# A change to a kernel

A Trainium2 kernel in raw Bass. Each change is traced through the code before it is run; then its result is given, and at the end why.

## The inputs

From the reference program:

~~~python
D_MODEL = 1024
BATCH = 1
SEQ = 512
DEPTH = 2
N_EVEN = (DEPTH + 1) // 2
N_ODD = DEPTH // 2
RMS_EPS = 1e-6
ROPE_THETA = 10000.0
Q_BLOCK = 128
GRID_W = 64
D_FF = 2816
A_HEADS = 4
A_DH = 64
A_QK = A_HEADS * 2 * A_DH
A_V = A_HEADS * 2 * A_DH
B_HEADS = 8
B_DH = 64
B_W = B_HEADS * B_DH
NA_ROWS = 8
NA_COLS = 16
C_WIDTH = 512
C_BLOCKS = 8
C_BW = C_WIDTH // C_BLOCKS
CONV_W = 4
RG_C = 8.0
D_HEADS = 8
D_NOPE = 64
D_ROPE = 32
D_VDIM = 64
D_Q_RANK = 256
D_KV_RANK = 128
EVEN_IN = 2 * A_QK + A_V + 3 * B_W
EVEN_MIX = A_V + B_W
ODD_IN = 2 * C_WIDTH + D_Q_RANK + D_KV_RANK + D_ROPE
ODD_MIX = C_WIDTH + D_HEADS * D_VDIM
kernel_name = "hybrid_diff_na_rglru_mla_encoder"
~~~

The reference program's inputs, by name, type and shape:

~~~text
x: float32 [1, 512, 1024]
ffn1_norm: float32 [2, 1024]
ffn1_wg: float32 [2, 1024, 2816]
ffn1_wu: float32 [2, 1024, 2816]
ffn1_wd: float32 [2, 2816, 1024]
mix_norm: float32 [2, 1024]
ffn2_norm: float32 [2, 1024]
ffn2_wg: float32 [2, 1024, 2816]
ffn2_wu: float32 [2, 1024, 2816]
ffn2_wd: float32 [2, 2816, 1024]
final_norm: float32 [1024]
ev_w_in: float32 [1, 1024, 3072]
ev_w_out: float32 [1, 1024, 1024]
diff_lam: float32 [1, 4, 64]
diff_subln: float32 [1, 128]
na_rpb: float32 [1, 8, 15, 31]
od_w_in: float32 [1, 1024, 1440]
od_w_out: float32 [1, 1024, 1024]
conv_w: float32 [1, 4, 512]
conv_b: float32 [1, 512]
rg_wa: float32 [1, 2, 8, 64, 64]
rg_ba: float32 [1, 2, 512]
rg_wx: float32 [1, 2, 8, 64, 64]
rg_bx: float32 [1, 2, 512]
rg_lam: float32 [1, 2, 512]
mla_gq: float32 [1, 256]
mla_gkv: float32 [1, 128]
mla_wuq: float32 [1, 256, 768]
mla_wukv: float32 [1, 128, 1024]
~~~

## The kernel

This version passes the check below. Parts that the changes do not touch are left out, as marked.

~~~python
from contextlib import ExitStack
import numpy as np
import concourse.bass as bass
from concourse import mybir
ACT = mybir.ActivationFunctionType
ALU = mybir.AluOpType
AX = mybir.AxisListType.X
F32 = mybir.dt.float32
F32R = mybir.dt.float32r
P = 128
SEQ, D, FF = 512, 1024, 2816
KD = D // P
TT = SEQ // P
NF = FF // P
PAIRS = NF // 2
UNIT = 2048
EPS = 1e-6
GRID_R, GRID_C = 8, 64
WIN = 32
WSTART = (0, 8, 24, 32)
# ... lines 21 to 29 left out
NS = 3
RP = PAIRS - NS
HALF = SEQ // 2
# ... lines 33 to 35 left out
STEPS = ((0, A11, B11), (0, A12, B21), (0, S2, S2), (0, S3, S3), (0, S1, S1), (0, S4, B22), (1, A11, B11),
         (0, A22, S4), (1, S2, S2), (1, A12, B21), (1, S1, S1), (1, S3, S3), (1, S4, B22), (1, A22, S4))
N_STEP = len(STEPS)
def build_trunk(nc, xT, units, gains, consts, colvec, lamvec, rpb, ident_d, perm_d, rope_a, rope_d, masks_d, out):
    ctx = ExitStack()
    with ctx:
        def sem(name):
            return ctx.enter_context(nc.semaphore(name))
# ... lines 44 to 51 stand in the diff
        rB = sb("rB", [P, SEQ])
        sqt = sb("sqt", [P, 2, SEQ])
        std = sqt[:, 0, :]
        acc = sb("acc", [P, SEQ])
# ... lines 56 to 59 left out
        small = sb("small", [P, 88])
# ... lines 61 to 111 left out
        bTl = sb("bTl", [P, 2, 3, 2 * P], F32R, even_mem)
        bm = sb("bm", [P, 2, 8, 8, WIN], F32, even_mem)
# ... lines 114 to 158 stand in the diff
        C_M8, C_P8 = 64, 72
        C_TMP = 12
        recs = small[:, 80:88]
        V_CW, V_CB, V_BA, V_BX, V_LAM, V_GQ, V_GKV, V_SUB = 0, 16, 20, 28, 36, 44, 46, 47
        def col(c, n=1):
            return small[:, c:c + n]
# ... lines 165 to 172 left out
        w_lo = sem("w_lo")
        w_hi_part = sem("w_hi_part")
        w_lo_part = sem("w_lo_part")
        w_half = sem("w_half")
# ... lines 177 to 203 left out
        def split_hi(act, c, p=0, n=UNIT):
            act.wait_ge(raw_in[c % 2], 16 * p + 16 * (c // 2 + 1))
            if c >= 2:
                act.wait_ge(w_half, 4 * p + 2 * (c - 1))
            nc.scalar.activation(wh[:, c % 2, 0:n], raw[:, c % 2, 0:n], ACT.Copy).then_inc(w_hi, 1)
        def split_lo(dve, c, p=0, n=UNIT):
            dve.wait_ge(w_hi, 2 * p + c + 1)
            nc.vector.tensor_tensor(wl[:, c % 2, 0:n], raw[:, c % 2, 0:n], wh[:, c % 2, 0:n].bitcast(F32),
                                    ALU.subtract).then_inc(w_lo, 1)
# ... lines 213 to 232 left out
        def three(dst, lh, ll, rh, rl, first, last, onto=False):
            nc.tensor.matmul(dst, lh, rh, start=first, stop=False, skip_group_check=onto)
            nc.tensor.matmul(dst, lh, rl, start=False, stop=False, skip_group_check=onto)
            return nc.tensor.matmul(dst, ll, rh, start=False, stop=last, skip_group_check=onto)
        def block_T(pe, dst, c, m, width=P, step=256, nt=KD, m_step=P):
# ... lines 238 to 256 left out
        def finish_dve(dve, n, scale, last_unit, held=KD, split=None):
# ... lines 258 to 453 left out
        def prods_act(act, f, B, r, r_next, c_down=None):
# ... lines 455 to 469 left out
        def prods_dve(dve, f, B, r, r_next, c_down=None):
# ... lines 471 to 519 left out
        def a_tile(i, k2, j=0):
# ... lines 521 to 703 left out
        odd_in = sem("odd_in")
        in_read = sem("in_read")
# ... lines 706 to 710 left out
        sig_done = sem("sig_done")
        th_done = sem("th_done")
# ... lines 713 to 719 stand in the diff
        iu_done = sem("iu_done")
        bt_done = sem("bt_done")
        h_done = sem("h_done")
        hs_done = sem("hs_done")
        gelu_done = sem("gelu_done")
        oc_done = sem("oc_done")
        omix_hi = sem("omix_hi")
        omix_lo = sem("omix_lo")
        csq_done = sem("csq_done")
        csq_sum = sem("csq_sum")
        cs_done = sem("cs_done")
        cstd_done = sem("cstd_done")
        crs_done = sem("crs_done")
# ... lines 733 to 754 stand in the diff
        SM = {n: sem("m_" + n) for n in STEP_SEMS + ("o",)}
        n_norm = sem("n_norm")
# ... lines 757 to 1163 left out
        def mla_step(i):
            h, q0 = i // 2, 2 * P * (i % 2)
# ... lines 1166 to 1193 stand in the diff
                        if z >= 3:
                            pe.wait_ge(SM["lo"], z - 2)
                        for k in range(TT):
# ... lines 1197 to 1202 stand in the diff
                    pe.wait_ge(SM["lo"], 2 * j + 2)
                    if j:
                        pe.wait_ge(SM["o"], j)
                    for k in range(TT):
                        mm = three(ps[:, 3, 0:2 * P], vdh[:, k, hp * P:(hp + 1) * P], vdl[:, k, hp * P:(hp + 1) * P],
                                   dTh[:, j % 2, k, :], dTl[:, j % 2, k, :], k == 0, k == TT - 1)
# ... lines 1209 to 1215 stand in the diff
                act.wait_ge(SM["turned"], 2 * (i - 1))
            for t in range(2):
                c = 2 * (i % 2) + t
                nc.scalar.activation(eD[:, i % 2, t, :], ps[:, mla_bank(i) + t, :], ACT.Exp, bias=col(C_NMX + c),
                                     accum_out=col(C_SUM + c)).then_inc(SM["exp"], 1)
        def mla_act(act):
            for i in range(20):
                j = i - 4
# ... lines 1224 to 1230 stand in the diff
                    if j >= 2:
                        act.wait_ge(SM["pv"], j - 1)
                    for t in range(2):
                        z = 2 * j + t
                        act.wait_ge(SM["turned"], z + 1)
                        nc.scalar.activation(dTh[:, j % 2, :, t * P:(t + 1) * P],
                                             ps[:, z % 3, :].rearrange("p (k q) -> p k q", k=TT),
                                             ACT.Copy).then_inc(SM["hi"], 1)
                if 1 <= i < 16:
# ... lines 1240 to 1245 stand in the diff
            nc.vector.tensor_reduce(col(C_NMX + b, 2), ps[:, mla_bank(i):mla_bank(i) + 2, :], AX, ALU.max,
                                    negate=True).then_inc(SM["max"], 1)
        def mla_dve(dve):
            for i in range(18):
# ... lines 1250 to 1259 left out
                if j >= 0:
                    for t in range(2):
                        z = 2 * j + t
                        dve.wait_ge(SM["hi"], z + 1)
                        nc.vector.tensor_tensor(dTl[:, j % 2, :, t * P:(t + 1) * P],
# ... lines 1265 to 1272 stand in the diff
                    rec = recs[:, 2 * (j % 2) + t:2 * (j % 2) + t + 1]
                    nc.gpsimd.tensor_tensor(eD[:, j % 2, t, :], eD[:, j % 2, t, :], rec.broadcast_to([P, SEQ]),
# ... lines 1275 to 1300 stand in the diff
            for dst, src in ((cosA, rope_a[0:P, :]), (sinA, rope_a[P:2 * P, :]), (permA, perm_d[:, 0:P])):
                act.dma_start(dst[:, :], src).then_inc(even_in, 16)
            act.dma_start(lamb, lamvec.partition_broadcast(P)).then_inc(even_in, 16)
        def even_load_bias(sp):
            sp.wait_ge(ssum_done, 2)
            sp.dma_start(mask, masks_d.rearrange("p (m c) -> p m c", m=3)).then_inc(mask_in, 16)
            for h in range(8):
                for j in range(8):
                    src = bass.AP(tensor=rpb.tensor, offset=960 * h + 64 * j, ap=[[1, 16], [64, 8], [1, 48]])
# ... lines 1310 to 1516 left out
        def qa_dve(dve, i):
# ... lines 1518 to 1525 left out
            hi, lo = (t_[:, i % 4, :] for t_ in ((qah, qal) if i < 4 else (kah, kal)))
# ... lines 1527 to 1536 left out
            na_pool(pool)
            finish_pool(pool, 2)
# ... lines 1539 to 1547 stand in the diff
            if i >= 4:
                pe.wait_ge(in_read, i - 3)
            if i in (8, 9):
                pe.wait_ge(cstd_done, i - 7)
            block_T(pe, ps[0:rows, i % 4, :], c, m, width=rows).then_inc(w_half, 1)
        def odd_pe(pe):
            pe.wait_ge(w_lo, BO + 1)
# ... lines 1555 to 1566 left out
            for g in range(8):
# ... lines 1568 to 1572 left out
                for kind in range(2):
# ... lines 1574 to 1577 left out
                        mm.then_inc(gate_done, 1)
                    else:
# ... lines 1580 to 1622 stand in the diff
                nc.scalar.activation(uh[:, k, :], u32[:, k, :], ACT.Copy).then_inc(u_hi, 1)
            split_hi(act, BO + 1)
# ... lines 1625 to 1639 left out
            for z, n in enumerate((256, 128)):
                act.wait_ge(cs_done, 2)
                nc.scalar.activation(sqt[:, z, :], ps[:, z, :], ACT.Sqrt, bias=col(C_EPS),
                                     scale=1.0 / n).then_inc(cstd_done, 1)
            u_hi_act(3)
            for g in range(8):
                c, d = g // 2, g % 2
                for kind in range(2):
                    act.wait_ge(gate_done, 2 * g + kind + 1) if (g, kind) != (7, 1) else                         act.wait_ge(w_half, 2 * (U_GATE + 1))
                    dst = (ra, iu)[kind][:, g, :]
                    nc.scalar.activation(dst, ps[:, 4 + 2 * (g % 2) + kind, :], ACT.Sigmoid,
                                         bias=vec((V_BA, V_BX)[kind] + 4 * d + c)).then_inc(sig_done, 1)
            split_hi(act, U_GATE + 2)
            for g in range(8):
                c, d = g // 2, g % 2
                act.wait_ge(sig_done, 2 * g + 1)
                nc.scalar.activation(th[:, g, :], ra[:, g, :], ACT.Tanh, scale=col(C_P8 + 4 * d + c)).then_inc(th_done, 1)
            for g in range(8):
# ... lines 1658 to 1716 stand in the diff
                dst = (xcp[:, i, 1:SEQ + 1] if i < 4 else cq[:, i - 4, :] if i < 7 else kpe[:, :] if i == 7
                       else gc[:, i - 8, :])
                dve.wait_ge(w_half, 2 * c + m + 1)
                nc.vector.tensor_tensor(dst, ps[0:rows, i % 4, :], rB[0:rows, :], ALU.mult).then_inc(in_read, 1)
# ... lines 1721 to 1750 left out
            for k in range(3):
                dve.wait_ge(cqn_done, k + 1)
                nc.vector.tensor_copy(cqh[:, k, :], cq[:, k, :]).then_inc(cq_hi, 1)
            for k in range(3):
                dve.wait_ge(cq_hi, k + 1)
                nc.vector.tensor_tensor(cql[:, k, :], cq[:, k, :], cqh[:, k, :].bitcast(F32),
                                        ALU.subtract).then_inc(cq_lo, 1)
            split_lo(dve, U_GATE + 2)
# ... lines 1759 to 1839 stand in the diff
            dve.wait_ge(in_read, k + 1)
            dve.wait_ge(pad_done, 2)
            for j in range(4):
# ... lines 1843 to 1845 left out
                else:
                    dve.wait_ge(u_done, 4 * k + j)
                    ins = nc.vector.scalar_tensor_tensor(u32[:, k, :], xcp[:, k, j:j + SEQ], vec(V_CW + 4 * j + k),
                                                         u32[:, k, :], ALU.mult, ALU.add)
# ... lines 1850 to 1885 stand in the diff
        @block.sync
        def _(sp):
# ... lines 1888 to 1907 left out
        def _(pool):
# ... lines 1909 to 1967 left out
def unit_cols(w, width=256):
    k, n = w.shape
    return w.reshape(k // P, P, n // width, width).transpose(2, 1, 0, 3).reshape(-1, (k // P) * width)
def unit_rows(w):
    n, d = w.shape
    return w.reshape(n // 256, 2, P, d).transpose(0, 2, 1, 3).reshape(-1, 2 * d)
def unit_quarters(w):
    return w.reshape(2, 4, P, 2, 512).transpose(0, 3, 2, 1, 4).reshape(-1, UNIT)
def padded(a):
    return np.concatenate([a, np.zeros((a.shape[0], UNIT - a.shape[1]), a.dtype)], axis=1)
# ... lines 1978 to 1985 left out
def rope_rows(dim, rows, first):
    inv = (1.0 / (np.float32(10000.0) ** (np.arange(0, dim, 2, dtype=np.float32) / np.float32(dim)))).astype(np.float32)
    ang = (inv[:, None] * np.arange(SEQ, dtype=np.float32)[None, :]).astype(np.float32)
    reps = 2 * (rows - first) // dim
    c, s = (np.concatenate([f] + [g(ang).astype(np.float32)] * reps) for f, g in
            ((np.ones((first, SEQ), np.float32), np.cos), (np.zeros((first, SEQ), np.float32), np.sin)))
    return np.concatenate([c, s])
def rope_perm(dim, rows, first):
    m = np.zeros((rows, rows), np.float32)
    for r in range(first, rows):
        if (r - first) % dim < dim // 2:
            m[r + dim // 2, r] = -1.0
        else:
            m[r - dim // 2, r] = 1.0
    return m
def window_masks():
    m = np.full((3, 16, 8, WIN), NEG, np.float32)
    for k, t in ((0, 0), (1, 1), (2, 3)):
        for c in range(16):
            lo = min(max(16 * t + c - 8, 0), GRID_C - 16) - WSTART[t]
            m[k, c, :, lo:lo + 16] = 0.0
    return m.transpose(1, 2, 0, 3).reshape(P, 3 * WIN)
def kernel(**inputs):
# ... lines 2009 to 2011 left out
    ev, od = i["ev_w_in"][0], i["od_w_in"][0]
    parts = []
    parts += ffn_units(i["ffn1_wg"][0], i["ffn1_wu"][0], i["ffn1_wd"][0])
# ... lines 2015 to 2030 stand in the diff
    norms = [i["ffn1_norm"][0], i["mix_norm"][0], i["ffn2_norm"][0], i["ffn1_norm"][1], i["mix_norm"][1],
             i["ffn2_norm"][1], i["final_norm"]]
    taps = np.concatenate([channels(i["conv_w"][0, j]) for j in range(4)], axis=1)
    colvec = np.concatenate([taps, channels(i["conv_b"][0]), channels(i["rg_ba"][0].reshape(-1)),
                             channels(i["rg_bx"][0].reshape(-1)), channels(i["rg_lam"][0].reshape(-1)),
                             channels(i["mla_gq"][0]), channels(i["mla_gkv"][0]), channels(i["diff_subln"][0])], axis=1)
# ... lines 2037 to 2051 stand in the diff
    args = [nc.dram_tensor("in_" + k, v.shape, mybir.dt.from_np(v.dtype), kind="ExternalInput").ap() for k, v in arrays.items()]
    args.append(nc.dram_tensor("outT", (D, SEQ), F32, kind="ExternalOutput").ap())
# ... lines 2054 to 2056 left out
~~~

## The check

Each version is built for the chip and then run in the instruction-level simulator with its race detector on. The run must end, and the outputs must be finite and agree with the reference within bounds. A version can fail by a data race, a semaphore race, a deadlock, NaN or inf, wrong values, a read of memory that it has not written, or a refusal by the build. The simulator fills memory that was never written with NaN and refuses most reads of bytes that still belong to an earlier tile.

## Change 1, to the kernel above

~~~diff
--- before.py
+++ after.py
@@ -44,8 +44,11 @@
         def sb(name, shape, dt=F32, stack=ctx):
             return stack.enter_context(nc.sbuf_tensor(name, shape, dt))
         x = sb("x", [P, KD, SEQ])
-        xgh = sb("xgh", [P, KD, SEQ], F32R)
-        xgl = sb("xgl", [P, KD, SEQ], F32R)
+        xg_mem = ExitStack()
+        xgh = sb("xgh", [P, KD, SEQ], F32R, xg_mem)
+        xgl = sb("xgl", [P, KD, SEQ], F32R, xg_mem)
+        xg_mem.close()
+        xg32 = sb("xg32", [P, 2 * KD, SEQ])
         raw = sb("raw", [P, 2, UNIT])
         wh = sb("wh", [P, 2, UNIT], F32R)
         wl = sb("wl", [P, 2, UNIT], F32R)
@@ -114,45 +117,52 @@
         sB = sqt[:, :, :].rearrange("p s (h k) -> p s h k", h=2)
         even_mem.close()
         odd_mem = ExitStack()
-        cosD = sb("cosD", [96, SEQ], F32, odd_mem)
-        sinD = sb("sinD", [96, SEQ], F32, odd_mem)
-        permD = sb("permD", [96, 96], F32, odd_mem)
-        cq_mem = ExitStack()
-        cq = sb("cq", [P, 3, SEQ], F32, cq_mem)
-        cqh = sb("cqh", [P, 3, SEQ], F32R, cq_mem)
-        cql = sb("cql", [P, 3, SEQ], F32R, cq_mem)
-        kpe = sb("kpe", [96, SEQ], F32, cq_mem)
-        cq_mem.close()
-        eD = sb("eD", [P, 2, 2, SEQ], F32, odd_mem)
-        oD = sb("oD", [P, 4, SEQ], F32, odd_mem)
-        dT_mem = ExitStack()
-        dTh = sb("dTh", [P, 2, TT, 2 * P], F32R, dT_mem)
-        dTl = sb("dTl", [P, 2, TT, 2 * P], F32R, dT_mem)
-        dT_mem.close()
-        rest = sb("rest", [P, 1024], F32, odd_mem)
+        ra = sb("ra", [P, 8, SEQ], F32, odd_mem)
+        gc = sb("gc", [P, 4, SEQ], F32, odd_mem)
+        rg_mem = ExitStack()
         u_mem = ExitStack()
         uh = sb("uh", [P, 4, SEQ], F32R, u_mem)
         ul = sb("ul", [P, 4, SEQ], F32R, u_mem)
         u_mem.close()
-        rg_mem = ExitStack()
         th = sb("th", [P, 8, SEQ], F32, rg_mem)
+        iu = sb("iu", [P, 8, SEQ], F32, rg_mem)
+        u32 = sb("u32", [P, 4, SEQ], F32, rg_mem)
         xcp = sb("xcp", [P, 4, SEQ + 3], F32, rg_mem)
-        gc = sb("gc", [P, 4, SEQ], F32, rg_mem)
-        u32 = sb("u32", [P, 4, SEQ], F32, rg_mem)
-        ra = sb("ra", [P, 8, SEQ], F32, rg_mem)
-        iu = sb("iu", [P, 8, SEQ], F32, rg_mem)
         rg_mem.close()
-        qd32 = sb("qd32", [96, 2, SEQ], F32, odd_mem)
-        qdc = sb("qdc", [96, 2, SEQ], F32, odd_mem)
-        qds = sb("qds", [96, 2, SEQ], F32, odd_mem)
-        qdh = sb("qdh", [96, 8, SEQ], F32R, odd_mem)
-        qdl = sb("qdl", [96, 8, SEQ], F32R, odd_mem)
-        kdh = sb("kdh", [96, 8, SEQ], F32R, odd_mem)
-        kdl = sb("kdl", [96, 8, SEQ], F32R, odd_mem)
+        qrh = sb("qrh", [P, 2, SEQ], F32R, odd_mem)
+        qrl = sb("qrl", [P, 2, SEQ], F32R, odd_mem)
+        krh = sb("krh", [P, 2, SEQ], F32R, odd_mem)
+        krl = sb("krl", [P, 2, SEQ], F32R, odd_mem)
+        qnh = sb("qnh", [P, 4, SEQ], F32R, odd_mem)
+        qnl = sb("qnl", [P, 4, SEQ], F32R, odd_mem)
+        knh = sb("knh", [P, 4, SEQ], F32R, odd_mem)
+        knl = sb("knl", [P, 4, SEQ], F32R, odd_mem)
+        sb("xcp_end", [P, 12], F32, odd_mem)
+        cosD = sb("cosD", [P, SEQ], F32, odd_mem)
+        sinD = sb("sinD", [P, SEQ], F32, odd_mem)
+        permD = sb("permD", [P, P], F32, odd_mem)
+        cq_mem = ExitStack()
+        cq = sb("cq", [P, 3, SEQ], F32, cq_mem)
+        kpe = sb("kpe", [P, SEQ], F32, cq_mem)
+        cqh = sb("cqh", [P, 3, SEQ], F32R, cq_mem)
+        cql = sb("cql", [P, 3, SEQ], F32R, cq_mem)
+        qr32 = sb("qr32", [P, 2, SEQ], F32, cq_mem)
+        cq_mem.close()
+        eD = sb("eD", [P, 2, 2, SEQ], F32, odd_mem)
+        dTh = sb("dTh", [P, 2, TT, 2 * P], F32R, odd_mem)
+        dTl = sb("dTl", [P, 2, TT, 2 * P], F32R, odd_mem)
         vdh, vdl = xgh[:, 4:8, :], xgl[:, 4:8, :]
+        def bt(g):
+            return xg32[:, KD * (g % 2) + g // 2, :]
+        def oD(k):
+            return (sqt[:, 0, :], sqt[:, 1, :], acc[:, :], rB[:, :])[k]
+        def r_sin(i):
+            return sqt[:, i % 2, :]
+        def r_cos(i):
+            return rB[:, :] if i == 1 else acc[:, :]
         odd_mem.close()
         ps = ctx.enter_context(nc.psum_tensor("ps", [P, 8, 512], F32))
-        C_EPS, C_NLAM = 0, 1
+        C_EPS, C_NLAM, C_KR = 0, 1, 2
         C_RN = 4
         C_NMX, C_SUM, C_REC, C_CF = 12, 16, 20, 24
         C_LAM = 60
@@ -713,7 +723,7 @@
         tmax_done = sem("tmax_done")
         a_done = sem("a_done")
         asq_done = sem("asq_done")
-        asqo_done = sem("asqo_done")
+        asqe_done = sem("asqe_done")
         vv_done = sem("vv_done")
         mult_done = sem("mult_done")
         one_done = sem("one_done")
@@ -733,22 +743,20 @@
         cqn_done = sem("cqn_done")
         cq_hi = sem("cq_hi")
         cq_lo = sem("cq_lo")
-        qd_ps = sem("qd_ps")
-        kd_ps = sem("kd_ps")
-        vd_ps = sem("vd_ps")
-        qd32_done = sem("qd32_done")
-        qdc_done = sem("qdc_done")
-        rotd_done = sem("rotd_done")
-        qds_done = sem("qds_done")
-        qdr_done = sem("qdr_done")
-        qd_hi = sem("qd_hi")
-        qd_lo = sem("qd_lo")
-        kd_hi = sem("kd_hi")
-        kd_lo = sem("kd_lo")
-        kr_hi = sem("kr_hi")
-        kr_lo = sem("kr_lo")
+        prep_done = sem("prep_done")
         vd_hi = sem("vd_hi")
         vd_lo = sem("vd_lo")
+        kn_hi = sem("kn_hi")
+        kn_lo = sem("kn_lo")
+        qn_hi = sem("qn_hi")
+        qn_lo = sem("qn_lo")
+        qr32_done = sem("qr32_done")
+        r_sin_done = sem("r_sin_done")
+        r_cos_done = sem("r_cos_done")
+        r_sum_done = sem("r_sum_done")
+        r_hi = sem("r_hi")
+        r_lo = sem("r_lo")
+        half_done = sem("half_done")
         setup_act_done = sem("setup_act_done")
         STEP_SEMS = ("scores", "max", "exp", "rec", "turned", "hi", "lo", "pv")
         SN = {n: sem("n_" + n) for n in STEP_SEMS + ("scores_read", "o_hi", "o_lo")}
@@ -1166,28 +1174,45 @@
             return h, h // 2, slice(64 * (h % 2), 64 * (h % 2) + 64), q0
         def mla_bank(i):
             return 4 if i % 2 else 6
-        def mla_scores_pe(pe, i):
-            h, _, _, q0 = mla_step(i)
-            for ready, n in ((qd_lo, h + 1), (kd_lo, h + 1), (kr_lo, h + 1)):
-                pe.wait_ge(ready, n)
-            if i >= 2:
-                pe.wait_ge(SM["exp"], 2 * (i - 1))
-            for t in range(2):
-                q = [k[:, h, q0 + t * P:q0 + (t + 1) * P] for k in (qdh, qdl)]
-                three(ps[:, mla_bank(i) + t, :], *q, kdh[:, h, :], kdl[:, h, :],
-                      True, True).then_inc(SM["scores"], 1)
+        def mla_scores_pe(pe, i, half):
+            h, hp, rows, q0 = mla_step(i)
+            b, v = h // 4, h % 4 // 2
+            turned = slice(64, P) if h % 2 == 0 else slice(0, 64)
+            nope = [(qb[rows, hp, q0:q0 + 2 * P], kb[rows, hp, :])
+                    for qb, kb in ((qnh, knh), (qnh, knl), (qnl, knh))]
+            rope = [(qb[turned, b, q0:q0 + 2 * P], kb[turned, v, :])
+                    for qb, kb in ((qrh, krh), (qrh, krl), (qrl, krh))]
+            if half == 0:
+                pe.wait_ge(qn_lo, hp + 1)
+                pe.wait_ge(kn_lo, hp + 1)
+                pe.wait_ge(r_lo, 3 + b)
+                if i >= 2:
+                    pe.wait_ge(SM["exp"], 2 * (i - 1))
+                else:
+                    pe.wait_ge(qr32_done, 2)
+                if i == 1:
+                    pe.wait_ge(qn_lo, 4)
+            else:
+                pe.wait_ge(half_done, 2 * i + 2)
+            for s in range(3):
+                for t in range(2):
+                    q, k = (nope if t == half else rope)[s]
+                    mm = nc.tensor.matmul(ps[:, mla_bank(i) + t, :], q[:, t * P:(t + 1) * P], k,
+                                          start=half == 0 and s == 0, stop=half == 1 and s == 2)
+                    if s == 2:
+                        mm.then_inc(SM["scores"] if half else half_done, 1)
+                    if i == 0 and half == 0 and s == 0 and t == 0:
+                        mm.then_inc(w_half, 2)
         def mla_pe(pe):
             for i in range(19):
-                if i == 1:
-                    pe.wait_ge(kd_lo, 8)
                 if 1 <= i < 16:
-                    mla_scores_pe(pe, i)
+                    mla_scores_pe(pe, i, 0)
                 j = i - 2
                 if 0 <= j < 16:
                     if j == 0:
                         pe.wait_ge(vd_lo, 4)
-                        pe.wait_ge(qd_lo, 8)
-                        pe.wait_ge(kr_lo, 8)
+                        pe.wait_ge(qn_lo, 4)
+                        pe.wait_ge(r_lo, 4)
                     for t in range(2):
                         z = 2 * j + t
                         pe.wait_ge(m_norm, z + 1)
@@ -1197,6 +1222,8 @@
                             mm = nc.tensor.transpose(ps[:, z % 3, k * P:(k + 1) * P],
                                                      eD[:, j % 2, t, k * P:(k + 1) * P], ident[:, :])
                         mm.then_inc(SM["turned"], 1)
+                if 1 <= i < 16:
+                    mla_scores_pe(pe, i, 1)
                 j = i - 3
                 if 0 <= j < 16:
                     _, hp, _, _ = mla_step(j)
@@ -1209,7 +1236,7 @@
                     mm.then_inc(SM["pv"], 1)
                 if i >= 17:
                     pe.wait_ge(SM["exp"], 32)
-                    down_mixer_part(pe, U_WO, 0, i - 17, (4, 5, 6, 7), lambda k: (omix_lo, k + 1), {}, False)
+                    down_mixer_part(pe, U_WO, 0, i - 17, (4, 5, 6, 7), {}, False)
         def mla_exp_act(act, i):
             act.wait_ge(SM["max"], i + 1)
             if i >= 2:
@@ -1224,7 +1251,7 @@
                 if j >= 0:
                     _, hp, rows, q0 = mla_step(j)
                     act.wait_ge(SM["pv"], j + 1)
-                    nc.scalar.activation(oD[rows, hp, q0:q0 + 2 * P], ps[rows, 3, 0:2 * P],
+                    nc.scalar.activation(oD(hp)[rows, q0:q0 + 2 * P], ps[rows, 3, 0:2 * P],
                                          ACT.Copy).then_inc(SM["o"], 1)
                 j = i - 2
                 if 0 <= j < 16:
@@ -1240,6 +1267,14 @@
                     mla_exp_act(act, i)
                 if 1 <= i < 9:
                     split_hi_part(act, U_WO + (i - 1) // 4, (i - 1) % 4, 2 + (i - 1) // 4)
+                if i >= 4 and i % 4 == 3:
+                    od_hi_act(act, (i - 7) // 4)
+        def od_hi_act(act, k):
+            act.wait_ge(SM["o"], 4 * k + 4)
+            nc.scalar.activation(knh[:, k, :], oD(k), ACT.Copy).then_inc(omix_hi, 1)
+        def od_lo_dve(dve, k):
+            dve.wait_ge(omix_hi, k + 1)
+            nc.vector.tensor_tensor(knl[:, k, :], oD(k), knh[:, k, :].bitcast(F32), ALU.subtract).then_inc(omix_lo, 1)
         def mla_max_dve(dve, i):
             b = 2 * (i % 2)
             dve.wait_ge(SM["scores"], 2 * i + 2)
@@ -1265,8 +1300,9 @@
                                                 ps[:, z % 3, :].rearrange("p (k q) -> p k q", k=TT),
                                                 dTh[:, j % 2, :, t * P:(t + 1) * P].bitcast(F32),
                                                 ALU.subtract).then_inc(SM["lo"], 1)
+                if i in (8, 12, 16):
+                    od_lo_dve(dve, i // 4 - 2)
         def mla_pool(pool):
-            pool.wait_ge(kr_lo, 8)
             for j in range(16):
                 pool.wait_ge(SM["rec"], j + 1)
                 for t in range(2):
@@ -1275,26 +1311,28 @@
                                             ALU.mult).then_inc(m_norm, 1)
                 if 1 <= j < 9:
                     split_lo_part(pool, U_WO + (j - 1) // 4, (j - 1) % 4, 2 + (j - 1) // 4)
-        def down_mixer_part(pe, B, j, k2, banks, split_done, gates, last):
+        def down_mixer_part(pe, B, j, k2, banks, gates, last):
             c = B + j
             s = c % 2
+            k = 2 * j + k2
+            mh, ml = (knh, knl) if k < 4 else (xgh, xgl)
             pe.wait_ge(w_lo, c + 1)
-            pe.wait_ge(*split_done(2 * j + k2))
+            pe.wait_ge(omix_lo, k + 1)
             for b in banks:
                 if b in gates:
                     pe.wait_ge(*gates[b])
                 o = k2 * D + b * P
                 mm = three(ps[:, b, :], wh[:, s, o:o + P], wl[:, s, o:o + P],
-                           xgh[:, 2 * j + k2, :], xgl[:, 2 * j + k2, :], j == 0 and k2 == 0, False)
+                           mh[:, k, :], ml[:, k, :], j == 0 and k2 == 0, False)
             if last:
                 mm.then_inc(w_half, last)
-        def down_mixer_pe(pe, B, split_done, gates):
+        def down_mixer_pe(pe, B, gates):
             for k2 in range(2):
-                down_mixer_part(pe, B, 0, k2, range(4), split_done, {} if k2 else gates, 2 * k2)
+                down_mixer_part(pe, B, 0, k2, range(4), {} if k2 else gates, 2 * k2)
             for j in (1, 2):
                 for k2 in range(2):
-                    down_mixer_part(pe, B, j, k2, range(KD), split_done, {}, 1)
-            pe.wait_ge(*split_done(7))
+                    down_mixer_part(pe, B, j, k2, range(KD), {}, 1)
+            pe.wait_ge(omix_lo, 8)
             down_last_pe(pe, B + 3, lambda k2: (xgh[:, 6 + k2, :], xgl[:, 6 + k2, :]))
         def even_load(act):
             act.wait_ge(x_new, 8)
@@ -1539,9 +1577,9 @@
         BO = U_ODD
         MS = 96 ** -0.5
         INB = ([(BO + i // 2, i % 2, P) for i in range(4)] + [(BO + 2, 0, P), (BO + 2, 1, P), (BO + 3, 0, P),
-               (BO + 3, 1, 96)] + [(BO + 5 + i // 2, i % 2, P) for i in range(4)])
+               (BO + 3, 1, P)] + [(BO + 5 + i // 2, i % 2, P) for i in range(4)])
         N_IN = len(INB)
-        U_GATE, U_UQ, U_UKV, U_WO = BO + 4, BO + 7, BO + 8, BO + 9
+        U_GATE, U_UKV, U_UQ, U_WO = BO + 4, BO + 7, BO + 8, BO + 9
         def odd_block_pe(pe, i):
             c, m, rows = INB[i]
             pe.wait_ge(w_lo, c + 1)
@@ -1580,43 +1618,60 @@
                         mm.then_inc(w_half, 2)
             for i in range(8, N_IN):
                 odd_block_pe(pe, i)
+            prep_pe(pe)
+            mla_pe(pe)
+            down_mixer_pe(pe, U_WO, {0: (SM["lo"], 32), 3: (SM["o"], 16)})
+        def prep_pe(pe):
+            sq, sk = U_UQ % 2, U_UKV % 2
+            def turn(bank, src):
+                nc.tensor.matmul(ps[:, bank, :], permD[:, :], src, start=True, stop=True).then_inc(prep_done, 1)
+            def query(bank, o, free=False):
+                for k in range(2):
+                    c = k * 768 + o
+                    mm = three(ps[:, bank, :], wh[:, sq, c:c + P], wl[:, sq, c:c + P],
+                               cqh[:, k, :], cql[:, k, :], k == 0, k == 1)
+                    if k == 0 and free:
+                        mm.then_inc(w_half, 2)
+                mm.then_inc(prep_done, 1)
             pe.wait_ge(odd_in, 48)
+            pe.wait_ge(in_read, 8)
+            pe.wait_ge(sig_done, 16)
+            turn(4, kpe[:, :])
             pe.wait_ge(w_lo, U_UKV + 1)
             pe.wait_ge(cq_lo, 3)
-            pe.wait_ge(in_read, N_IN)
-            pe.wait_ge(sig_done, 16)
-            sq, sk = U_UQ % 2, U_UKV % 2
             for t in range(TT):
-                if t >= 2:
-                    pe.wait_ge(vd_lo, t - 1)
-                wv = [w_[:, sk, 0:1024].rearrange("p (h e) -> p h e", h=8)[:, :, 64:128] for w_ in (wh, wl)]
-                three(ps[:, 6 + t % 2, :], cqh[:, 2, t * P:(t + 1) * P], cql[:, 2, t * P:(t + 1) * P],
-                      *wv, True, True).then_inc(vd_ps, 1)
-            rotd_pe(pe, 0)
-            for h in range(8):
-                if h >= 2:
-                    pe.wait_ge(qd32_done, h)
-                for k in range(2):
-                    o = k * 768 + h * 96
-                    mm = three(ps[0:96, h % 2, :], wh[:, sq, o:o + 96], wl[:, sq, o:o + 96],
-                               cqh[:, k, :], cql[:, k, :], k == 0, k == 1)
-                mm.then_inc(*((qd_ps, 1) if h < 7 else (w_half, 2)))
-                if h >= 2:
-                    pe.wait_ge(kd_lo, h - 1)
-                three(ps[:, 4 + h % 2, :], wh[:, sk, h * P:(h + 1) * P], wl[:, sk, h * P:(h + 1) * P],
-                      cqh[:, 2, :], cql[:, 2, :], True, True).then_inc(*((kd_ps, 1) if h < 7 else (w_half, 2)))
-                rotd_pe(pe, h + 1)
-                if h == 6:
-                    pe.wait_ge(vd_lo, 4)
-                    mla_scores_pe(pe, 0)
-            mla_pe(pe)
-            down_mixer_pe(pe, U_WO, lambda k: (omix_lo, k + 1), {0: (SM["lo"], 32), 3: (SM["o"], 16)})
-        def rotd_pe(pe, i):
-            pe.wait_ge(qd32_done, i + 1)
-            if i >= 2:
-                pe.wait_ge(qds_done, i - 1)
-            nc.tensor.matmul(ps[0:96, 2 + i % 2, :], permD[:, :], qd32[:, i % 2, :],
-                             start=True, stop=True).then_inc(rotd_done, 1)
+                if t == 3:
+                    pe.wait_ge(in_read, 9)
+                three(ps[:, (5 + t) % 8, :], cqh[:, 2, t * P:(t + 1) * P], cql[:, 2, t * P:(t + 1) * P],
+                      wh[:, sk, 512:1024], wl[:, sk, 512:1024], True, True).then_inc(prep_done, 1)
+            for a in range(4):
+                if a < 3:
+                    pe.wait_ge(in_read, 10 + a)
+                else:
+                    pe.wait_ge(r_sin_done, 1)
+                three(ps[:, 1 + a, :], wh[:, sk, a * P:(a + 1) * P], wl[:, sk, a * P:(a + 1) * P],
+                      cqh[:, 2, :], cql[:, 2, :], True, True).then_inc(prep_done, 1)
+            pe.wait_ge(w_lo, U_UQ + 1)
+            pe.wait_ge(vd_lo, 1)
+            query(5, 512, True)
+            pe.wait_ge(vd_lo, 2)
+            query(6, 640)
+            pe.wait_ge(vd_lo, 3)
+            query(7, 0)
+            pe.wait_ge(vd_lo, 4)
+            pe.wait_ge(qr32_done, 1)
+            turn(0, qr32[:, 0, :])
+            pe.wait_ge(kn_lo, 1)
+            query(1, 128)
+            pe.wait_ge(kn_lo, 2)
+            pe.wait_ge(qr32_done, 2)
+            turn(2, qr32[:, 1, :])
+            pe.wait_ge(kn_lo, 3)
+            query(3, 256)
+            pe.wait_ge(kn_lo, 4)
+            query(4, 384)
+            mla_scores_pe(pe, 0, 0)
+            mla_scores_pe(pe, 0, 1)
         def odd_act(act):
             def u_hi_act(k):
                 act.wait_ge(u_done, 4 * k + 4)
@@ -1658,59 +1713,59 @@
                 c, d = g // 2, g % 2
                 act.wait_ge(th_done, g + 1)
                 nc.scalar.activation(ra[:, g, :], ra[:, g, :], ACT.Exp, scale=col(C_M8 + 4 * d + c)).then_inc(a_done, 1)
+                if g % 2:
+                    act.wait_ge(a_done, g + 1)
+                    if g >= 4:
+                        act.wait_ge(vv_done, g - 3)
+                    nc.scalar.activation(sq_of(g), ra[:, g, :], ACT.Square).then_inc(asq_done, 1)
+            split_hi(act, U_UKV, n=1024)
             for g in range(8):
                 act.wait_ge(vv_done, g + 1)
                 nc.scalar.activation(th[:, g, :], th[:, g, :], ACT.Sqrt).then_inc(mult_done, 1)
             split_hi(act, U_UQ, n=1536)
+            for t in range(TT):
+                act.wait_ge(prep_done, 2 + t)
+                nc.scalar.activation(vdh[:, t, :], ps[:, (5 + t) % 8, :], ACT.Copy).then_inc(vd_hi, 1)
+            act.wait_ge(iu_done, 8)
+            for a in range(4):
+                act.wait_ge(prep_done, 6 + a)
+                nc.scalar.activation(knh[:, a, :], ps[:, 1 + a, :], ACT.Copy).then_inc(kn_hi, 1)
+            act.wait_ge(bt_done, 8)
+            act.wait_ge(r_sum_done, 1)
+            for v in range(2):
+                nc.scalar.activation(krh[:, v, :], r_sin(0), ACT.Copy, scale=col(C_KR + v)).then_inc(r_hi, 1)
+            for b in range(2):
+                act.wait_ge(prep_done, 10 + b)
+                nc.scalar.activation(qr32[:, b, :], ps[:, 5 + b, :], ACT.Copy, scale=MS).then_inc(qr32_done, 1)
+            qn_hi_act(act, 0)
+            qn_hi_act(act, 1)
+            qr_hi_act(act, 0)
+            qn_hi_act(act, 2)
+            qr_hi_act(act, 1)
+            qn_hi_act(act, 3)
+            mla_exp_act(act, 0)
+            mla_act(act)
             for c in range(4):
                 act.wait_ge(in_read, 9 + c)
                 nc.scalar.activation(gc[:, c, :], gc[:, c, :], ACT.Gelu_apprx_tanh).then_inc(gelu_done, 1)
-            split_hi(act, U_UKV, n=1024)
             for c in range(4):
                 act.wait_ge(oc_done, c + 1)
-                nc.scalar.activation(xgh[:, c, :], gc[:, c, :], ACT.Copy).then_inc(omix_hi, 1)
-            vd_hi_act(act, 0)
-            vd_hi_act(act, 1)
-            for i in range(10):
-                if i == 0:
-                    act.wait_ge(omix_lo, 4)
-                    nc.scalar.activation(qd32[:, 0, :], kpe[:, :], ACT.Copy).then_inc(qd32_done, 1)
-                elif i < 9:
-                    act.wait_ge(qd_ps, i) if i < 8 else act.wait_ge(w_half, 2 * (U_UQ + 1))
-                    if i >= 2:
-                        act.wait_ge(qdc_done, i - 1)
-                        act.wait_ge(rotd_done, i - 1)
-                    nc.scalar.activation(qd32[:, i % 2, :], ps[0:96, (i - 1) % 2, :], ACT.Copy,
-                                         scale=MS).then_inc(qd32_done, 1)
-                h = i - 1
-                if 0 <= h < 8:
-                    act.wait_ge(kd_ps, h + 1) if h < 7 else act.wait_ge(w_half, 2 * (U_UKV + 1))
-                    nc.scalar.activation(kdh[0:64, h, :], ps[0:64, 4 + h % 2, :], ACT.Copy).then_inc(kd_hi, 1)
-                if i == 9:
-                    mla_exp_act(act, 0)
-                if i >= 2:
-                    qd_hi_act(act, i - 1)
-                if i >= 1 and i < 9:
-                    act.wait_ge(qdr_done, 1)
-                    nc.scalar.activation(kdh[64:96, i - 1, :], kpe[64:96, :], ACT.Copy).then_inc(kr_hi, 1)
-                if i == 0:
-                    vd_hi_act(act, 2)
-                    vd_hi_act(act, 3)
-            mla_act(act)
-            for k in range(4):
-                act.wait_ge(SM["o"], 4 * k + 4)
-                if k == 0:
+                if c == 0:
                     act.wait_ge(SM["pv"], 16)
-                nc.scalar.activation(xgh[:, 4 + k, :], oD[:, k, :], ACT.Copy).then_inc(omix_hi, 1)
-            for j in range(2, 5):
+                nc.scalar.activation(xgh[:, 4 + c, :], gc[:, c, :], ACT.Copy).then_inc(omix_hi, 1)
+                if c == 0:
+                    split_hi(act, U_WO + 2)
+            for j in (3, 4):
                 split_hi(act, U_WO + j)
             finish_act(act, 5, U_WO + 3)
-        def vd_hi_act(act, t):
-            act.wait_ge(vd_ps, t + 1)
-            nc.scalar.activation(vdh[:, t, :], ps[:, 6 + t % 2, :], ACT.Copy).then_inc(vd_hi, 1)
-        def qd_hi_act(act, i):
-            act.wait_ge(qdr_done, i + 1)
-            nc.scalar.activation(qdh[:, i - 1, :], qds[:, i % 2, :], ACT.Copy).then_inc(qd_hi, 1)
+        def qn_bank(a):
+            return (7, 1, 3, 4)[a]
+        def qn_hi_act(act, a):
+            act.wait_ge(prep_done, (12, 14, 16, 17)[a])
+            nc.scalar.activation(qnh[:, a, :], ps[:, qn_bank(a), :], ACT.Copy, scale=MS).then_inc(qn_hi, 1)
+        def qr_hi_act(act, b):
+            act.wait_ge(r_sum_done, 2 + b)
+            nc.scalar.activation(qrh[:, b, :], r_sin(1 + b), ACT.Copy).then_inc(r_hi, 1)
         def odd_dve(dve):
             def evac(i):
                 c, m, rows = INB[i]
@@ -1759,81 +1814,94 @@
             for g in range(8):
                 dve.wait_ge(th_done, g + 1)
                 nc.vector.tensor_scalar(th[:, g, :], th[:, g, :], 2.0 ** -115, None, ALU.max).then_inc(tmax_done, 1)
-            evac(8)
             for g in range(8):
-                if g % 2:
+                if g % 2 == 0:
                     dve.wait_ge(a_done, g + 1)
                     if g >= 4:
                         dve.wait_ge(vv_done, g - 3)
-                    nc.vector.tensor_tensor(sq_of(g), ra[:, g, :], ra[:, g, :], ALU.mult).then_inc(asqo_done, 1)
-                    dve.wait_ge(asqo_done, g // 2 + 1)
+                    nc.vector.tensor_tensor(sq_of(g), ra[:, g, :], ra[:, g, :], ALU.mult).then_inc(asqe_done, 1)
+                    dve.wait_ge(asqe_done, g // 2 + 1)
                 else:
                     dve.wait_ge(asq_done, g // 2 + 1)
                 dve.wait_ge(tmax_done, g + 1)
                 nc.vector.scalar_tensor_tensor(th[:, g, :], sq_of(g), 1.0, th[:, g, :],
                                                ALU.add, ALU.mult).then_inc(vv_done, 1)
                 if g == 5:
-                    evac(9)
-            evac(10)
-            def mix_lo_dve(c):
-                dve.wait_ge(omix_hi, c + 1)
-                nc.vector.tensor_tensor(xgl[:, c, :], gc[:, c, :], xgh[:, c, :].bitcast(F32),
-                                        ALU.subtract).then_inc(omix_lo, 1)
-            for c in range(4):
+                    split_lo(dve, U_UKV, n=1024)
+            for i in range(8, N_IN):
+                evac(i)
+            prep_dve(dve)
+            mla_max_dve(dve, 0)
+            mla_dve(dve)
+            def oc_dve(c):
                 for g in (2 * c, 2 * c + 1):
                     rev = slice(None, None, -1) if g % 2 else slice(None)
                     dve.wait_ge(bt_done, g + 1)
-                    nc.vector.tensor_tensor_scan(th[:, g, rev], ra[:, g, rev], iu[:, g, rev], 0.0,
+                    nc.vector.tensor_tensor_scan(bt(g)[:, rev], ra[:, g, rev], bt(g)[:, rev], 0.0,
                                                  ALU.mult, ALU.add).then_inc(h_done, 1)
-                if c == 0:
-                    evac(11)
-                    split_lo(dve, U_UQ, n=1536)
-                if c:
-                    mix_lo_dve(c - 1)
                 dve.wait_ge(h_done, 2 * c + 2)
-                nc.vector.tensor_tensor(th[:, g, :], th[:, g, :], th[:, g - 1, :], ALU.add).then_inc(hs_done, 1)
+                nc.vector.tensor_tensor(bt(g), bt(g), bt(g - 1), ALU.add).then_inc(hs_done, 1)
                 dve.wait_ge(hs_done, c + 1)
                 dve.wait_ge(gelu_done, c + 1)
-                nc.vector.tensor_tensor(gc[:, c, :], gc[:, c, :], th[:, g, :], ALU.mult).then_inc(oc_done, 1)
-            split_lo(dve, U_UKV, n=1024)
-            mix_lo_dve(3)
-            def vd_lo_dve(t):
-                dve.wait_ge(vd_hi, t + 1)
-                nc.vector.tensor_tensor(vdl[:, t, :], ps[:, 6 + t % 2, :], vdh[:, t, :].bitcast(F32),
-                                        ALU.subtract).then_inc(vd_lo, 1)
-            for t in range(TT):
-                vd_lo_dve(t)
-            for i in range(9):
-                if i == 8:
-                    mla_max_dve(dve, 0)
-                dve.wait_ge(odd_in, 48)
-                dve.wait_ge(rotd_done, i + 1)
-                if i >= 3:
-                    dve.wait_ge(qd_lo, i - 2)
-                nc.vector.tensor_tensor(qds[:, i % 2, :], ps[0:96, 2 + i % 2, :], sinD[:, :],
-                                        ALU.mult).then_inc(qds_done, 1)
-                dve.wait_ge(qdc_done, i + 1)
-                dve.wait_ge(qds_done, i + 1)
-                nc.vector.tensor_tensor(qds[:, i % 2, :] if i else kpe[:, :], qds[:, i % 2, :], qdc[:, i % 2, :],
-                                        ALU.add).then_inc(qdr_done, 1)
-                h = i - 1
-                if h >= 0:
-                    dve.wait_ge(kd_hi, h + 1)
-                    nc.vector.tensor_tensor(kdl[0:64, h, :], ps[0:64, 4 + h % 2, :], kdh[0:64, h, :].bitcast(F32),
-                                            ALU.subtract).then_inc(kd_lo, 1)
-                if i:
-                    dve.wait_ge(qd_hi, i)
-                    nc.vector.tensor_tensor(qdl[:, i - 1, :], qds[:, i % 2, :], qdh[:, i - 1, :].bitcast(F32),
-                                            ALU.subtract).then_inc(qd_lo, 1)
-            mla_dve(dve)
-            for k in range(4):
-                dve.wait_ge(omix_hi, 4 + k + 1)
-                nc.vector.tensor_tensor(xgl[:, 4 + k, :], oD[:, k, :], xgh[:, 4 + k, :].bitcast(F32),
+                nc.vector.tensor_tensor(gc[:, c, :], gc[:, c, :], bt(g), ALU.mult).then_inc(oc_done, 1)
+            def oc_lo_dve(c):
+                dve.wait_ge(omix_hi, 4 + c + 1)
+                nc.vector.tensor_tensor(xgl[:, 4 + c, :], gc[:, c, :], xgh[:, 4 + c, :].bitcast(F32),
                                         ALU.subtract).then_inc(omix_lo, 1)
+            oc_dve(0)
+            od_lo_dve(dve, 3)
+            oc_dve(1)
+            oc_lo_dve(0)
             dve.wait_ge(w_lo, U_WO + 2)
-            for j in range(2, 5):
+            split_lo(dve, U_WO + 2)
+            oc_lo_dve(1)
+            oc_dve(2)
+            oc_dve(3)
+            oc_lo_dve(2)
+            oc_lo_dve(3)
+            for j in (3, 4):
                 split_lo(dve, U_WO + j)
             finish_dve(dve, 5, 1.0, U_WO + 3)
+        def prep_dve(dve):
+            def turned(i, bank, nth):
+                dve.wait_ge(prep_done, nth)
+                if i == 2:
+                    dve.wait_ge(r_lo, 2)
+                nc.vector.tensor_tensor(r_sin(i), ps[:, bank, :], sinD[:, :], ALU.mult).then_inc(r_sin_done, 1)
+                dve.wait_ge(r_cos_done, i + 1)
+                dve.wait_ge(r_sin_done, i + 1)
+                nc.vector.tensor_tensor(r_sin(i), r_sin(i), r_cos(i), ALU.add).then_inc(r_sum_done, 1)
+            def query_lo(a):
+                dve.wait_ge(qn_hi, a + 1)
+                nc.vector.scalar_tensor_tensor(qnl[:, a, :], ps[:, qn_bank(a), :], MS, qnh[:, a, :].bitcast(F32),
+                                               ALU.mult, ALU.subtract).then_inc(qn_lo, 1)
+            def query_turned_lo(b):
+                dve.wait_ge(r_hi, 3 + b)
+                nc.vector.tensor_tensor(qrl[:, b, :], r_sin(1 + b), qrh[:, b, :].bitcast(F32),
+                                        ALU.subtract).then_inc(r_lo, 1)
+            dve.wait_ge(odd_in, 48)
+            turned(0, 4, 1)
+            split_lo(dve, U_UQ, n=1536)
+            for t in range(TT):
+                dve.wait_ge(vd_hi, t + 1)
+                nc.vector.tensor_tensor(vdl[:, t, :], ps[:, (5 + t) % 8, :], vdh[:, t, :].bitcast(F32),
+                                        ALU.subtract).then_inc(vd_lo, 1)
+            for a in range(4):
+                dve.wait_ge(kn_hi, a + 1)
+                nc.vector.tensor_tensor(knl[:, a, :], ps[:, 1 + a, :], knh[:, a, :].bitcast(F32),
+                                        ALU.subtract).then_inc(kn_lo, 1)
+            for v in range(2):
+                dve.wait_ge(r_hi, v + 1)
+                nc.vector.scalar_tensor_tensor(krl[:, v, :], r_sin(0), col(C_KR + v), krh[:, v, :].bitcast(F32),
+                                               ALU.mult, ALU.subtract).then_inc(r_lo, 1)
+            query_lo(0)
+            turned(1, 0, 13)
+            query_lo(1)
+            query_turned_lo(0)
+            turned(2, 2, 15)
+            query_lo(2)
+            query_turned_lo(1)
+            query_lo(3)
         def sq_of(g):
             return xcp[:, g % 4, 0:SEQ]
         def conv_dve(dve, k):
@@ -1850,36 +1918,32 @@
                 ins.then_inc(u_done, 1)
         def odd_pool(pool):
             pool.wait_ge(x_new, 8 * 4)
-            for dst, src in ((cosD, rope_d[0:96, :]), (sinD, rope_d[96:192, :]), (permD, perm_d[0:96, P:P + 96])):
+            for dst, src in ((cosD, rope_d[0:P, :]), (sinD, rope_d[P:2 * P, :]), (permD, perm_d[:, P:2 * P])):
                 pool.dma_start(dst[:, :], src).then_inc(odd_in, 16)
             pool.wait_ge(csq_done, 2)
             nc.gpsimd.tensor_tensor(sqt[:, 1, :], sqt[:, 0, :], sqt[:, 1, :], ALU.add).then_inc(csq_sum, 1)
+            pool.wait_ge(odd_in, 48)
+            pool.wait_ge(in_read, 8)
+            pool.wait_ge(cs_done, 2)
+            nc.gpsimd.tensor_tensor(r_cos(0), kpe[:, :], cosD[:, :], ALU.mult).then_inc(r_cos_done, 1)
             for g in range(8):
                 pool.wait_ge(sig_done, 2 * g + 2)
                 nc.gpsimd.tensor_tensor(iu[:, g, :], iu[:, g, :], u32[:, g // 2, :], ALU.mult).then_inc(iu_done, 1)
-            for g in range(0, 8, 2):
-                pool.wait_ge(a_done, g + 1)
-                if g >= 4:
-                    pool.wait_ge(vv_done, g - 3)
-                nc.gpsimd.tensor_tensor(sq_of(g), ra[:, g, :], ra[:, g, :], ALU.mult).then_inc(asq_done, 1)
             for g in range(8):
                 first = SEQ - 1 if g % 2 else 0
                 pool.wait_ge(mult_done, g + 1)
                 nc.gpsimd.memset(th[:, g, first:first + 1], 1.0).then_inc(one_done, 1)
+                if g == 0:
+                    pool.wait_ge(w_half, 2 * U_UKV)
                 pool.wait_ge(one_done, g + 1)
-                nc.gpsimd.tensor_tensor(iu[:, g, :], iu[:, g, :], th[:, g, :], ALU.mult).then_inc(bt_done, 1)
-            pool.wait_ge(odd_in, 48)
-            for i in range(9):
-                pool.wait_ge(qd32_done, i + 1)
-                if i >= 2:
-                    pool.wait_ge(qdr_done, i - 1)
-                    pool.wait_ge(kr_lo, i - 1)
-                nc.gpsimd.tensor_tensor(qdc[:, i % 2, :], qd32[:, i % 2, :], cosD[:, :], ALU.mult).then_inc(qdc_done, 1)
-                if i:
-                    pool.wait_ge(kr_hi, i)
-                    pool.wait_ge(qdc_done, i + 1)
-                    nc.gpsimd.tensor_tensor(kdl[64:96, i - 1, :], kpe[64:96, :], kdh[64:96, i - 1, :].bitcast(F32),
-                                            ALU.subtract).then_inc(kr_lo, 1)
+                nc.gpsimd.tensor_tensor(bt(g), iu[:, g, :], th[:, g, :], ALU.mult).then_inc(bt_done, 1)
+            for b in range(2):
+                pool.wait_ge(qr32_done, b + 1)
+                if b == 0:
+                    pool.wait_ge(in_read, N_IN)
+                else:
+                    pool.wait_ge(r_sum_done, 1)
+                nc.gpsimd.tensor_tensor(r_cos(1 + b), qr32[:, b, :], cosD[:, :], ALU.mult).then_inc(r_cos_done, 1)
             mla_pool(pool)
             finish_pool(pool, 5)
         block = ctx.enter_context(nc.Block())
@@ -2015,16 +2079,21 @@
     parts += [unit_cols(ev), unit_quarters(i["ev_w_out"][0])]
     parts += ffn_units(i["ffn2_wg"][0], i["ffn2_wu"][0], i["ffn2_wd"][0])
     parts += ffn_units(i["ffn1_wg"][1], i["ffn1_wu"][1], i["ffn1_wd"][1])
-    ckv_kr = np.concatenate([od[:, 1280:1408], od[:, 1344:1440], np.zeros((D, 32), od.dtype)], axis=1)
+    ckv_kr = np.concatenate([od[:, 1280:1408]] + 4 * [od[:, 1408:1440]], axis=1)
     gates = np.zeros((P, 2, 2, 4, P), od.dtype)
     for d in range(2):
         for k, w in enumerate((i["rg_wa"], i["rg_wx"])):
             for n in range(8):
                 r = slice(64 * (n % 2), 64 * (n % 2) + 64)
                 gates[r, d, k, n // 2, r] = w[0, d, n]
-    uq = i["mla_wuq"][0].reshape(2, P, 768).transpose(1, 0, 2).reshape(P, 1536)
+    uq = i["mla_wuq"][0].reshape(2 * P, 8, 96)
+    uq = np.concatenate([uq[:, :, 0:64].reshape(2 * P, 512), uq[:, [1, 3, 0, 2, 5, 7, 4, 6], 64:96].reshape(2 * P, 256)],
+                        axis=1)
+    uq = uq.reshape(2, P, 768).transpose(1, 0, 2).reshape(P, 1536)
+    ukv = i["mla_wukv"][0].reshape(P, 8, 2, 64).transpose(0, 2, 1, 3).reshape(P, 1024)
+    wo = np.concatenate([i["od_w_out"][0][512:1024], i["od_w_out"][0][0:512]])
     parts += [unit_cols(od[:, 0:512]), unit_cols(od[:, 1024:1280]), unit_cols(ckv_kr), gates.reshape(P, UNIT),
-              unit_cols(od[:, 512:1024]), padded(uq), padded(i["mla_wukv"][0]), unit_rows(i["od_w_out"][0])]
+              unit_cols(od[:, 512:1024]), padded(ukv), padded(uq), unit_rows(wo)]
     parts += ffn_units(i["ffn2_wg"][1], i["ffn2_wu"][1], i["ffn2_wd"][1])
     units = np.concatenate(parts)
     assert units.shape == (N_UNITS * P, UNIT)
@@ -2037,15 +2106,15 @@
     colvec = np.concatenate([colvec, np.zeros((P, 48 - colvec.shape[1]), colvec.dtype)], axis=1)
     small = np.zeros((P, 88), np.float32)
     small[:, 0] = EPS
+    small[:, 2] = np.arange(P) % 64 < 32
+    small[:, 3] = np.arange(P) % 64 >= 32
     rpb = np.pad(i["na_rpb"][0][:, ::-1, ::-1], ((0, 0), (0, 0), (16, 17)))
-    perm = np.zeros((P, P + 96), np.float32)
-    perm[:, 0:P] = rope_perm(64, P, 0)
-    perm[0:96, P:] = rope_perm(32, 96, 64)
+    perm = np.concatenate([rope_perm(64, P, 0), rope_perm(32, P, 0)], axis=1)
     arrays = {
         "xT": i["x"][0].T, "units": units, "gains": np.concatenate([channels(g) for g in norms], axis=1),
         "consts": small, "colvec": colvec, "lamvec": i["diff_lam"][0].reshape(-1), "rpb": rpb.reshape(-1),
         "ident": np.eye(P, dtype=np.float32), "perm": perm, "rope_a": rope_rows(64, P, 0),
-        "rope_d": rope_rows(32, 96, 64), "masks": window_masks(),
+        "rope_d": rope_rows(32, P, 0), "masks": window_masks(),
     }
     arrays = {k: np.ascontiguousarray(v) for k, v in arrays.items()}
     nc = bacc.Bacc("TRN2", target_bir_lowering=False, num_devices=1)
~~~

### Trace

1. Hunks in order.
- `xgh`/`xgl` get their own stack, closed at once, and `xg32` [P,16,512] F32 takes the same 32 KiB.
- The odd-layer SBUF map is rebuilt. New helpers are `bt`, `oD(k)`, `r_sin`, `r_cos`, and `C_KR` = 2.
- `asqe_done` and the prep semaphores replace the per-head ones.
- `mla_scores_pe` is split into halves, K=64 each, with `half_done`.
- `oD(hp)`, `od_hi_act`, `od_lo_dve` use `knh/knl` for the mixed attention output.
- `down_mixer_part` takes k<4 from `knh/knl` and waits on `omix_lo` itself.
- `U_UKV` and `U_UQ` swap. Block 7 has 128 rows. `prep_pe`, act, DVE and pool prep are new.
- Host side: `ckv_kr`, `uq`, `ukv`, `wo`, `perm`, `rope_d` and `small` columns 2, 3.

2. SBUF map, relative to odd_mem: `ra` 0-16K, `gc` 16-24K, `uh/ul` 24-40K, `th` 24-40K, `iu` 40-56K, `u32` 56-64K, `xcp` 64K to 72K+48. The later set is `qrh/qrl` 24-32K, `krh/krl` 32-40K, `qnh/qnl` 40-56K, `knh` 56-64K, `knl` 64-72K, then 48 bytes for the tail of `xcp`. `cosD`, `sinD`, `permD` take 4.5K, and the cq group takes 6+2+6+6+4 = 24K. `eD`, `dTh`, `dTl` are 8K each, also 24K. The sizes add up to 102960 bytes against 102784 before, so growth is about 176 bytes. The overall total cannot be formed.

3. Does prep overwrite live recurrence data? `knh` is written after `act.wait_ge(iu_done, 8)`, the last read of `u32`. `knl` overlies `sq_of`, and its writer follows `kn_hi`, after act passed `vv_done` 8. `krh`, `qrh` and `qnh` follow `act.wait_ge(bt_done, 8)`, the last read of `th` and `iu`. The DVE low parts follow the act high parts. Each overlap closes on those waits.

4. `eD` overlies `cq` and `kpe`. The first exp waits for max, hence for scores 0, hence for `r_lo` 3. That lies behind DVE's `r_cos_done` 1 (the pool read of `kpe`) and PE's turn. `dTh` is written after `turned`, behind every PE read of `cqh`. `dTl` overlies the end of `cql` and `qr32`. Pool's last `qr32` read is `r_cos_done` 3, waited in `turned(2, ...)`. Closed.

5. Is `bt` in xgh[0:4]/xgl[0:4] written while blocks 8-11 still read them? `pool.wait_ge(w_half, 2 * U_UKV)` is 2(BO+7), reached when both blocks of BO+6 are done. The values live through MLA, and `vdh/vdl` use only rows 4-7. Rows 4-7 are rewritten after `pv` 16. Separate.

6. Squares: act at g=1,3,5,7 waits `a_done` g+1, and at 5 and 7 waits `vv_done` 2 and 4. DVE at 4 and 6 waits `vv_done` 1 and 3. The slot of g is that of g-4, so vv_done g-3 is the exact count. After g=5 DVE waits for `w_hi` of U_UKV, which act gives after g=7, needing only `vv_done` 4. Act's split of BO+7 needs 2(BO+6), from PE blocks 8 and 9, which need `in_read` 5 and 6. Block 11 needs 8. None needs `evac(8)`, so there is no cycle.

7. `prep_done` numbering: turn(4)=1, values 2-5 (banks 5,6,7,0), keys 6-9 (banks 1-4), queries 10, 11, 12 (banks 5,6,7), turn(0)=13, query(1)=14, turn(2)=15, query(3)=16, query(4)=17. The readers wait 1, 2+t, 6+a, 10+b, (12,14,16,17), 13, 15. All agree.

8. Bank reuse: 4-7 follow `sig_done` 16. Bank 0 follows `in_read` 9; banks 1-3 follow 10, 11, 12; bank 4 follows `r_sin_done` 1. Banks 5, 6, 7, 0 are reused after `vd_lo` 1..4 and banks 1..4 after `kn_lo` 1..4. Scores 0 in banks 6 and 7 wait `qr32_done` 2 and `qn_lo` 1. Scores 1 in banks 4 and 5 wait `qn_lo` 4. Transposes into 0-2 wait `qn_lo` 4 and `r_lo` 4. Closed.

9. Does prep deadlock? Act: values, keys, krh, qr32, qn0, qn1, qr0, qn2, qr1, qn3. DVE: turn 0, UQ split, value and key lows, krl, q0, turn 1, q1, qr0, turn 2, q2, qr1, q3. qn1 needs PE 14, behind `kn_lo` 1 and turn 13, behind `qr32_done` 1. qr0 needs `r_sum` 2, which DVE reaches after q0. Pool's `r_cos(2)` waits `r_sum` 1 for `acc`; `r_cos(1)` in rB waits `in_read` 12. `r_sin(2)` waits `r_lo` 2 before reusing sqt row 0. Every edge points backwards.

10. Halved scores: for an even head, nope runs on rows 0-63 and rope on 64-127. Half 0 writes nope to bank b and rope to b+1; half 1 crosses. The Trainium skill's PSUM page warns that different row tiles must not write one bank together. `pe.wait_ge(half_done, 2 * i + 2)` separates the halves (i=0: 2; i=15: 32), and within a half the banks differ. The next step uses the other bank pair. Start is only at half 0, s=0, so the second half accumulates.

11. Could moving half 1 behind the transposes of i-2 lock MLA? Transposes need `m_norm` of i-2, from `rec` i-2, and `SM["lo"]` up to 2(i-2)-1, given in DVE's trip i-1. `mla_max_dve(i)` now follows those transposes. If `rec` of i-2 were issued after max of i, a cycle would arise. Those lines are left out, so that order stays undecided. Act's order (hi of i-2, then exp i) agrees with the new PE order.

12. Head mapping: query turn block 0 holds heads 1, 3, 0, 2. Head 0 uses rows 64-127 with v=0, mask p%64<32, rows 64-95, which is head 0. Head 3 uses rows 0-63 with v=1, rows 32-63, correct. `ukv` puts keys in 0-511 and values in 512-1023. `rope_rows(32,P,0)` gives 8 copies of 16 rows. MS scales both query parts, and `qnl` repeats MS before subtracting. `wo` swaps halves to match k<4 attention.

13. Weight release: the first query's k=0 product adds 2 for U_UKV, after all its reads. The first matmul of scores 0 adds 2 for U_UQ, after all queries. TensorE matmuls complete in order per the skill's tensor page, so both counts hold.

14. Output: act trips 7, 11, 15, 19 wait `o` 4, 8, 12, 16, and overwrite `knh[k]` after steps 4k..4k+3 have finished. DVE takes lows at 8, 12, 16, then the fourth after `oc_dve(0)`. `gelu_done` comes after act's `od_hi_act(3)`. U_WO is consumed with `omix_lo` 2, so `split_hi(act, U_WO + 2)` proceeds, then `oc_done` 2 is already reachable. `oD` rows reuse sqt, acc and rB after the `r_lo` 4 chain. No cycle.

15. Operand legality: pool touches only SBUF, and narrow PSUM writes are absent. `ACT.Copy` takes a [P,1] scale here; the skill's scalar page allows a per-partition scale pointer. `small` columns 2 and 3 come from the constants load; no printed line rewrites them.

16. No printed fault stands. The riskiest new access is the crossed row-tile write into a shared bank, closed by the `half_done` wait. What remains is the unprinted `rec` order in step 11. The forecast is that the version passes.

Verdict before the run: it passes the check (chance of passing: 77 in 100).

### Result

The version passed the check. It also gave the right result on a Trainium2 chip.

## Why change 1 passed

A near version failed with a data race:

~~~text
PsumBankConflict: PSUM bank conflict (core 0): PE WRITE(ps) and the earlier PE WRITE(ps) both use PSUM bank 6, partitions 0-31, and nothing orders them: the earlier instruction is PE instruction #8363 and engine PE is only synchronized with PE instructions through #8345. PSUM collision: two Tensor Engine matmuls from different row tiles (stationary operands at SBUF partitions 0 and 64, tiling mode 64x128) write the same PSUM bank quadrant (partitions 0-127 and 0-127) without ordering. The PE array runs different row tiles of one tiling mode concurrently; on trn2 this is NRT error 1004 (PSUM_COLLISION) at 4 or more fp32 columns per matmul and silently wrong sums at 1-2 columns.
[cut]
~~~

From that version to this one:

~~~diff
--- before.py
+++ after.py
@@ -757,4 +757,5 @@
         r_hi = sem("r_hi")
         r_lo = sem("r_lo")
+        half_done = sem("half_done")
         setup_act_done = sem("setup_act_done")
         STEP_SEMS = ("scores", "max", "exp", "rec", "turned", "hi", "lo", "pv")
@@ -1174,5 +1175,5 @@
         def mla_bank(i):
             return 4 if i % 2 else 6
-        def mla_scores_pe(pe, i):
+        def mla_scores_pe(pe, i, half):
             h, hp, rows, q0 = mla_step(i)
             b, v = h // 4, h % 4 // 2
@@ -1182,27 +1183,29 @@
             rope = [(qb[turned, b, q0:q0 + 2 * P], kb[turned, v, :])
                     for qb, kb in ((qrh, krh), (qrh, krl), (qrl, krh))]
-            pe.wait_ge(qn_lo, hp + 1)
-            pe.wait_ge(kn_lo, hp + 1)
-            pe.wait_ge(r_lo, 3 + b)
-            if i >= 2:
-                pe.wait_ge(SM["exp"], 2 * (i - 1))
+            if half == 0:
+                pe.wait_ge(qn_lo, hp + 1)
+                pe.wait_ge(kn_lo, hp + 1)
+                pe.wait_ge(r_lo, 3 + b)
+                if i >= 2:
+                    pe.wait_ge(SM["exp"], 2 * (i - 1))
+                else:
+                    pe.wait_ge(qr32_done, 2)
+                if i == 1:
+                    pe.wait_ge(qn_lo, 4)
             else:
-                pe.wait_ge(qr32_done, 2)
-            if i == 1:
-                pe.wait_ge(qn_lo, 4)
-            for half in range(2):
-                for s in range(3):
-                    for t in range(2):
-                        q, k = (nope if t == half else rope)[s]
-                        mm = nc.tensor.matmul(ps[:, mla_bank(i) + t, :], q[:, t * P:(t + 1) * P], k,
-                                              start=half == 0 and s == 0, stop=half == 1 and s == 2)
-                        if half == 1 and s == 2:
-                            mm.then_inc(SM["scores"], 1)
-                        if i == 0 and half == 0 and s == 0 and t == 0:
-                            mm.then_inc(w_half, 2)
+                pe.wait_ge(half_done, 2 * i + 2)
+            for s in range(3):
+                for t in range(2):
+                    q, k = (nope if t == half else rope)[s]
+                    mm = nc.tensor.matmul(ps[:, mla_bank(i) + t, :], q[:, t * P:(t + 1) * P], k,
+                                          start=half == 0 and s == 0, stop=half == 1 and s == 2)
+                    if s == 2:
+                        mm.then_inc(SM["scores"] if half else half_done, 1)
+                    if i == 0 and half == 0 and s == 0 and t == 0:
+                        mm.then_inc(w_half, 2)
         def mla_pe(pe):
             for i in range(19):
                 if 1 <= i < 16:
-                    mla_scores_pe(pe, i)
+                    mla_scores_pe(pe, i, 0)
                 j = i - 2
                 if 0 <= j < 16:
@@ -1220,4 +1223,6 @@
                                                      eD[:, j % 2, t, k * P:(k + 1) * P], ident[:, :])
                         mm.then_inc(SM["turned"], 1)
+                if 1 <= i < 16:
+                    mla_scores_pe(pe, i, 1)
                 j = i - 3
                 if 0 <= j < 16:
@@ -1666,5 +1671,6 @@
             pe.wait_ge(kn_lo, 4)
             query(4, 384)
-            mla_scores_pe(pe, 0)
+            mla_scores_pe(pe, 0, 0)
+            mla_scores_pe(pe, 0, 1)
         def odd_act(act):
             def u_hi_act(k):
~~~

The easiest place to break is the pair of score products that share a bank. For an even head, `nope` takes its operands from rows 0-63 and `rope` from rows 64-127. Half 0 puts `nope` in bank `mla_bank(i)` and `rope` in the next bank; half 1 crosses them. Each bank thus gets writes from both row tiles.

Within one half the two banks differ. Between halves, `pe.wait_ge(half_done, 2 * i + 2)` waits for both `s == 2` products of half 0, which add 1 each: 2 at i=0, 32 at i=15.

The near version issues the same products in the same crossed order, in one `for half in range(2)` loop with no `half_done`. Its message names bank 6, stationary operands at partitions 0 and 64, mode 64x128, and PE ordered only through an earlier instruction. Bank 6 belongs to even steps. The pair is likely a half 0 and a half 1 product of one such step.

The deciding rule is in the message, and the Trainium skill's PSUM page agrees: two different row tiles of one tiling mode may not write one bank quadrant unordered, and TensorE queue order is not enough. This version ran correctly on a chip; the near version's chip run is not shown.

The trace in hindsight. The forecast was right. Step 10 decided it: it named the crossed row tiles in one bank and closed them with the `half_done` wait, recounted as 2 and 32. Recounts of the SBUF sizes (102960 against 102784 bytes, 176 more), `prep_done` 1 to 17, the square slots, the head permutation and the `w_half` releases all agree. Step 11 rested on left-out lines: the place of the `rec` work in the DVE order, and the DVE trip that gives `SM["lo"]`. The pass settles that no cycle arises there. Step 15 held only for printed lines when it said columns 2 and 3 of `small` are not rewritten; the right result supports it.

To carry over. When a contraction is split into K=64 products at SBUF partitions 0 and 64 that accumulate in one PSUM bank, check for a semaphore wait between the two row tiles' writes, since both being on TensorE does not order them. Count that wait against every increment of each step.
